# A change to a kernel

A Trainium2 kernel in raw Bass. Each change is traced through the code before it is run; then its result is given, and at the end why.

## The inputs

From the reference program:

~~~python
D_MODEL = 2048
BATCH = 1
SEQ = 256
DEPTH = 1
GRID_W = 64
CTX_LEN = 256
MIX_WIDTH = D_MODEL
DA_HEADS = 8
DA_QK_DIM = 64
DA_V_DIM = 2 * DA_QK_DIM
DA_WIDTH = DA_HEADS * DA_V_DIM
NA_HEADS = 8
NA_HEAD_DIM = 128
NA_WIDTH = NA_HEADS * NA_HEAD_DIM
NA_WIN_ROWS = 8
NA_WIN_COLS = 16
Q_BLOCK = 128
ROPE_BASE = 10000.0
NORM_EPS = 1e-6
SUBLN_EPS = 1e-5
IN_COLS = 4 * DA_WIDTH + 4 * NA_WIDTH
NA_OFF = 4 * DA_WIDTH
CHUNK = 64
D_MIX = D_MODEL
D_CONV = D_MIX // 2
D_MLSTM = D_MIX - D_CONV
CONV_K = 3
M_HEADS = 8
M_HEAD_DIM = D_MLSTM // M_HEADS
D_IN = 3 * D_CONV + 4 * D_MLSTM + 2 * M_HEADS
PEER_HEADS = 8
N_KEYS = 128
N_EXPERTS = N_KEYS * N_KEYS
PEER_TOPK = 16
PEER_QDIM = 256
PEER_HALF = PEER_QDIM // 2
PEER_BLOCK = 128
ALPHA = (2 * DEPTH) ** 0.25
BETA = (8 * DEPTH) ** -0.25
LN_EPS = 1e-5
_drawn_inputs = setup_inputs
def setup_inputs(seed=0):
    out = dict(first_inputs(seed))
    for name, value in second_inputs(seed + 1).items():
        if name != "x":
            out[name + "_2"] = value
    return out
def setup_inputs(seed=0):
    import zlib
    import numpy as np
    out = dict(_drawn_inputs(seed))
    spreads = {}
    factors = {'norm_g': 8.0,
     'b_mod': 3.572,
     'lam_q1': 8.0,
     'lam_k1': 8.0,
     'lam_q2': 3.851,
     'lam_k2': 8.0,
     'subln_g': 8.0,
     'rpb': 8.0,
     'ln_in_b_2': 4.67,
     'conv_b_2': 8.0,
     'mh_norm_g_2': 5.159,
     'ln1_b_2': 5.065,
     'ln2_b_2': 5.616}
    for name, (base, spread) in spreads.items():
        noise = np.random.default_rng([zlib.crc32(name.encode()), seed]).standard_normal(out[name].shape)
        drawn = base * np.exp(spread * noise) if base else spread * noise
        out[name] = __import__('jax').numpy.asarray(drawn.astype(out[name].dtype))
    for name, factor in factors.items():
        out[name] = (out[name] * factor).astype(out[name].dtype)
    return out
~~~

## The kernel

This version passes the check below. Parts that the changes do not touch are left out, as marked.

~~~python
import concourse.bass as bass
from concourse import mybir
from contextlib import ExitStack, contextmanager
T = 256
D = 2048
P = 128
KT = D // P
TT = T // P
WA = 1024
HEADS = 8
SLAB = 1024
LAMBDA_INIT = 0.2
MASKED = -1e30
ALPHA = 2 ** 0.25
N_KEYS = 128
TOPK = 16
N_MOD, N_WIN_A, N_WIN_B, N_OUT, N_WIN2, N_OUT2, N_WQ, N_U, N_V = 96, 64, 64, 32, 112, 32, 32, 256, 256
NRAW = 4
# ... lines 19 to 23 left out
def loop(eng, count, step=1):
    with eng.Fori(0, count // step) as i:
        yield i * step if step > 1 else i
def peer_block_kernel(nc, io):
    F, R = mybir.dt.float32, mybir.dt.float32r
# ... lines 29 to 32 left out
    ds = bass.ds
# ... lines 34 to 37 left out
    def sem(name):
        used.append(nc.alloc_semaphore(name=name))
        return used[-1]
# ... lines 41 to 51 left out
    with ctx:
        def keep(name, shape, dt=F):
            return ctx.enter_context(nc.sbuf_tensor(name, shape, dt))
        raw = keep("raw", [P, NRAW, SLAB])
        w_hi = [keep(f"w_hi{i}", [P, SLAB], R) for i in range(2)]
        w_lo = [keep(f"w_lo{i}", [P, SLAB], R) for i in range(2)]
        raw_ready = [lasting_sem(f"raw_ready{i}") for i in range(NRAW)]
# ... lines 59 to 66 left out
        def pairs(eng, before, body, items=2 * HEADS):
# ... lines 68 to 77 left out
        def raw_wait(eng, slab):
            reg, off = slab
            if reg is None:
                eng.wait_ge(raw_ready[off % NRAW], 16 * (off // NRAW + 1))
            else:
                eng.wait_ge(raw_ready[off % NRAW], reg * 4 + 16 * (off // NRAW + 1))
        def load_slabs(sp, src, base, first, last):
            def one(reg, off):
                n = base + off if reg is None else reg + (base + off)
                src_at = off if reg is None else reg + off
                if base + off >= NRAW:
                    sp.wait_ge(lo_ready, n * 2 - 2 * (NRAW - 1))
                sp.dma_start(raw[:, off % NRAW, :], src(src_at)).then_inc(raw_ready[off % NRAW], 16)
            if last - first <= NRAW:
# ... lines 92 to 94 left out
            with loop(sp, last - first, NRAW) as i:
                for s in range(NRAW):
                    one(i, first + s)
        def round_slab(act, reg, m):
            raw_wait(act, (reg, m))
            for x, half in enumerate(HALVES):
                act.wait_ge(multiplied, halves(reg, m) + (x + 1))
                act.activation(w_hi[m % 2][:, half], raw[:, m % NRAW, half], ACT.Copy).then_inc(hi_ready, 1)
        def split_slab(dve, reg, m):
            for x, half in enumerate(HALVES):
                dve.wait_ge(hi_ready, halves(reg, m) + (x + 1))
                dve.tensor_tensor(w_lo[m % 2][:, half], raw[:, m % NRAW, half], w_hi[m % 2][:, half].bitcast(F),
                                  ALU.subtract).then_inc(lo_ready, 1)
        def carry(eng):
            eng.sem_inc(passed, 1)
# ... lines 110 to 138 left out
        g_dram = nc.dram_tensor("g_dram", (N_KEYS * N_KEYS * T, 1), F, kind="Internal").ap()
        g_blank = g_dram.rearrange("(i n c) o -> i n (c o)", n=8, c=N_KEYS * T // 8)
        g_by_row = g_dram.rearrange("(i j t) o -> i j (t o)", j=N_KEYS, t=T)
# ... lines 142 to 146 left out
        def bcast(row):
            return bass.AP(row.tensor, row.offset, [[0, P], [1, row.shape[-1]]])
        chains = {}
        def chain(eng, name):
            if name not in chains:
                chains[name] = [sem(name), 0]
# ... lines 153 to 169 left out
        for name, n in (("mod", N_MOD), ("a", N_WIN_A), ("b", N_WIN_B), ("out", N_OUT), ("in2", N_WIN2),
                        ("out2", N_OUT2), ("wq", N_WQ), ("u", N_U), ("v", N_V)):
# ... lines 172 to 193 left out
        h_buf = nc.alloc_sbuf_tensor_at("h_buf", [P, TT, D], F, offset=H_OFFSET)
        stats = keep("stats", [P, TT, 4, 6])
        mv = keep("mv", [P, TT, 8])
        def norm_stats(dve, step, y, t, asked):
# ... lines 198 to 201 left out
            dve.tensor_scalar(mv[:, t, 2:3], mv[:, t, 1:2], 1e-5, None, ALU.add).then_inc(asked, 1)
        def norm_apply(dve, step, y, t, given, given_before, g, b):
# ... lines 204 to 206 left out
            return dve.scalar_tensor_tensor(y[:, t, :], y[:, t, :], mv[:, t, 4:5], b[:, :], ALU.mult, ALU.add)
        with ExitStack() as first:
# ... lines 209 to 222 left out
            with ExitStack() as ph:
# ... lines 224 to 238 left out
                x_in = [sem(f"x_in{i}") for i in range(4)]
                c_in = sem("c_in")
                exp_c, silu_c, cc_round, cc_split, sq, rms_asked, rms_given, normed = (
                    sem(n) for n in ("exp_c", "silu_c", "cc_round", "cc_split", "sq", "rms_asked", "rms_given", "normed"))
                tr, tr_out, row_free, row_in, mod_tr, mod_out, lam_asked, lam_given, affine, x_round = (
                    sem(n) for n in ("tr", "tr_out", "row_free", "row_in", "mod_tr", "mod_out", "lam_asked", "lam_given",
                                     "affine", "x_round"))
                tr_outv = sem("tr_outv")
                with stage() as blk:
                    @blk.sync
                    def _(sp):
                        sp.dma_start(cin[:, :, :], io["c_cols"]).then_inc(c_in, 16)
                        load_slabs(sp, src_mod, 0, 0, NRAW)
                        load_slabs(sp, src_mod, 0, NRAW, N_MOD)
                        load_slabs(sp, src_a, base["a"], 0, NRAW)
# ... lines 254 to 264 left out
                    def _(act):
# ... lines 266 to 277 left out
                        act.sem_inc(row_free, 2)
                        for u in range(2):
                            for g in range(8):
                                round_slab(act, None, 8 * u + g + 1)
                                if g % 4 == 3:
# ... lines 283 to 286 left out
                                    act.activation(junk[:, :], xs[:, t, :], ACT.Square, accum_out=ms[:, t, 0:1]).then_inc(sq, 1)
# ... lines 288 to 313 left out
                    def _(dve):
                        step = chain(dve, "dve0")
                        dve.wait_ge(exp_c, 1)
                        step(dve.tensor_scalar(cex[:, :, :], cex[:, :, :], 1.0, None, ALU.add))
# ... lines 318 to 323 left out
                        split_slab(dve, None, 0)
                        mt = modT[:, :].rearrange("p (a w) -> p a w", w=2)
                        def add_bias(reg, tile):
                            n = tile + 1 if reg is None else reg * 2 + (tile + 1)
                            at4 = slice(4 * tile, 4 * tile + 4) if reg is None else ds(reg * 8 + 4 * tile, 4)
                            dve.wait_ge(mod_tr, n)
                            both = PS[:, 4 + tile % 2, :].rearrange("p (a w c) -> p a w c", a=4, w=2)[:, :, :, 0]
                            dve.tensor_tensor(mt[:, at4, :], both, bm[:, at4][:, :, None].broadcast_to([P, 4, 2]), ALU.add)\
                               .then_inc(mod_out, 1)
                        for u in range(2):
                            for g in range(8):
                                split_slab(dve, None, 8 * u + g + 1)
                        for t in range(4):
                            dve.wait_ge(sq, t + 1)
                            dve.tensor_scalar(ms[:, t, 1:2], ms[:, t, 0:1], 1.0 / D, 1e-6, ALU.mult, ALU.add)\
# ... lines 339 to 350 left out
                        dve.tensor_reduce(lam[:, 0:2], lamp[:, :, :], X, ALU.add).then_inc(lam_asked, 1)
                        dve.wait_ge(lam_given, 1)
                        step(dve.tensor_tensor(lam[:, 4:5], lam[:, 3:4], lam[:, 2:3], ALU.subtract))
                        dve.tensor_scalar(lam[:, 7:8], lam[:, 4:5], -LAMBDA_INIT, None, ALU.add)
                        with loop(dve, 3) as q:
                            for g in range(16):
                                split_slab(dve, q * 16, 16 + g + 1)
# ... lines 358 to 362 left out
                        for w in range(2):
                            i = dve.scalar_tensor_tensor(ab[:, w, :], mt[:, 16:32, w], 1.0, bm[:, 48:48 + KT],
                                                         ALU.add, ALU.mult)
                        step(i)
                        with loop(dve, 2) as q:
                            for g in range(16):
                                split_slab(dve, q * 16, 64 + g + 1)
                                if g % 2:
                                    k = g // 2
                                    kk = q * 8 + k
                                    for w in range(2):
                                        part = xT[:, kk, w * T:(w + 1) * T]
                                        i = dve.tensor_scalar(part, part, ab[:, w, ds(kk, 1)], mt[:, kk, w:w + 1],
                                                              ALU.mult, ALU.add)
# ... lines 377 to 380 left out
                    def _(pe):
                        pe.sem_inc(multiplied, 4)
# ... lines 383 to 396 left out
                        def mod_transposes(reg, pair):
                            for u in range(2):
# ... lines 399 to 406 left out
                                pe.sem_inc(row_free, 1)
# ... lines 408 to 421 left out
            def project(half_name, q_sb, k_sb, v_sb, g_sb, rope, nxt, ph, more_loads):
# ... lines 423 to 425 left out
                acc_free, copied, permuted, perm_free = (sem(f"{x}_{n}") for x in ("acc_free", "copied", "permuted", "perm_free"))
                staged = buf(f"staged_{n}", [P, 2, T], F, ph)
                roped = buf(f"roped_{n}", [P, 2, 2, T], F, ph)
                with stage() as blk:
                    @blk.sync
                    def _(sp):
                        load_slabs(sp, src, base[n], NRAW, N_WIN_A)
                        load_slabs(sp, nxt[0], nxt[1], 0, NRAW)
# ... lines 434 to 438 left out
                    def _(act):
                        act.sem_inc(acc_free, 2)
                        for part, dst, width in ((0, q_sb, T), (1, k_sb, 2 * T)):
                            m1 = m0 + 16 * part
                            with loop(act, HEADS, 2) as j:
                                for u in range(2):
# ... lines 445 to 447 left out
                                    if not rope:
                                        act.activation(dst[:, j + u, :], PS[:, u, 0:width], ACT.Copy).then_inc(acc_free, 1)
# ... lines 450 to 453 left out
                                    act.activation(staged[:, u, :], PS[:, u, 0:T], ACT.Copy).then_inc(acc_free, 1)
# ... lines 455 to 465 left out
                    def _(dve):
                        if rope:
                            dve.sem_inc(perm_free, 2)
                        step = chain(dve, f"dve_{n}")
                        rotated = sem(f"rotated_{n}")
                        for part, dst in ((0, q_sb), (1, k_sb)):
                            m1 = m0 + 16 * part
                            with loop(dve, HEADS, 2) as j:
                                for s in range(4):
                                    split_slab(dve, j * 2, m1 + s + 1)
                                for u in range(2 if rope else 0):
# ... lines 477 to 480 left out
                                    dve.tensor_tensor(dst[:, j + u, 0:T], roped[:, u, 0, :], roped[:, u, 1, :], ALU.add)\
                                       .then_inc(perm_free, 1)
                        for g in range(32):
                            split_slab(dve, None, m0 + 32 + g + 1)
                    @blk.tensor
                    def _(pe):
                        for part, cols in ((0, slice(0, T)), (1, slice(0, 2 * T))):
                            m1 = m0 + 16 * part
                            with loop(pe, HEADS, 2) as j:
                                for u in range(2):
                                    pe.wait_ge(acc_free, j + (8 * part + u + 1))
                                    for half in range(2):
                                        feature_slab(pe, PS[:, u, cols], j * 2, m1 + 2 * u + half, half, x_hi, x_lo, cols)
                                for u in range(2 if rope else 0):
                                    pe.wait_ge(acc_free, j + (8 * part + u + 3))
                                    pe.matmul(PS[:, 2 + u, 0:T], perm, staged[:, u, :], start=True, stop=True)\
                                      .then_inc(permuted, 1)
                        for part, nt in ((2, 4), (3, 2)):
                            for c in range(2):
                                m1 = m0 + 16 * part + 8 * c
                                if part == 2 and c == 1:
                                    pe.wait_ge(acc_free, 18)
# ... lines 503 to 509 left out
            def attend_a(q_sb, k_sb, v_sb, g_sb, ph):
# ... lines 511 to 521 left out
                (head_in, scores, mx, nm, exps, recips, recl, p1s, attn, attnT, attnT_sb, pv, o_out, o_squared, sub_g_in,
                 weighted, mean, root, root_r) = (
                    sem("a_" + x) for x in names)
                blank = sem("a_blank")
                with stage() as blk:
# ... lines 527 to 549 left out
                    def _(pe):
# ... lines 551 to 561 left out
                        def start():
                            pe.sem_inc(o_out, 2)
                            score(None, 0)
                            score(None, 1)
                        def item(reg, e):
# ... lines 567 to 575 left out
                            for c in range(4):
                                head = e // 2 * P
                                feats = slice(head, head + P) if reg is None else ds(reg * P + head, P)
# ... lines 579 to 583 left out
                    def _(dve):
# ... lines 585 to 590 left out
                        def weigh(reg, e):
# ... lines 592 to 599 left out
                            dve.scalar_tensor_tensor(at_[:, t, :], pr[t][:, 0, :], sm[:, t, 6:7], pr[t][:, 1, :],
                                                     ALU.mult, ALU.add).then_inc(attn, 1)
# ... lines 602 to 614 left out
                        dve.tensor_scalar(ss[:, 1, :, :], ss[:, 0, :, :], 1.0 / P / part, 1e-5 / part, ALU.mult, ALU.add)\
# ... lines 616 to 626 left out
                    def _(act):
                        act.preload_act_table(ACT.Exp)
                        def exponentials(reg, e):
                            t = e % 2
                            act.wait_ge(nm, past(reg, e + 1, 2))
                            for i in range(2):
                                act.activation(pr[t][:, i, :], PS[:, 2 * t + i, :], ACT.Exp, bias=sm[:, t, 2 + i:3 + i],
                                               scale=0.125, accum_out=sm[:, t, 4 + i:5 + i]).then_inc(exps, 1)
                        def item(reg, e):
# ... lines 636 to 640 left out
                            feats = slice(head, head + P) if reg is None else ds(reg * P + head, P)
                            act.wait_ge(o_squared, past(reg, e + 1, 2))
                            act.activation(junk[:, :], PS[:, 6 + t, 0:P], ACT.Square,
                                           accum_out=ss[:, 0, past(reg, e // 2), t:t + 1]).then_inc(o_squared, 1)
# ... lines 645 to 647 left out
                        def start():
                            exponentials(None, 0)
                            exponentials(None, 1)
                            act.sem_inc(o_squared, 1)
# ... lines 652 to 654 left out
            def attend_b(q_sb, k_sb, v_sb, g_sb, bias, ph):
# ... lines 656 to 661 left out
                head_in, scores, biased, mx, exps, recips, attnT, attnT_sb, pv, o_out = (
                    sem("b_" + x) for x in names)
                scale = float(P) ** -0.5
                with stage() as blk:
# ... lines 666 to 677 left out
                    def _(pe):
# ... lines 679 to 686 left out
                        def start():
                            pe.sem_inc(o_out, 2)
                            score(None, 0)
                            score(None, 1)
                        def item(reg, e):
# ... lines 692 to 700 left out
                            for c in range(4):
                                head = e // 2 * P
                                feats = slice(head, head + P) if reg is None else ds(reg * P + head, P)
# ... lines 704 to 708 left out
                    def _(dve):
                        def add_bias(reg, e):
                            t = e % 2
                            dve.wait_ge(scores, past(reg, e + 1, 2))
                            dve.scalar_tensor_tensor(sc[:, t, 0:T], PS[:, t, 0:T], scale, bias[:, t, past(reg, e // 2), :],
                                                     ALU.mult, ALU.add)
# ... lines 715 to 731 left out
                    def _(act):
                        act.preload_act_table(ACT.Exp)
                        def exponential(reg, e):
                            t = e % 2
                            act.wait_ge(mx, past(reg, e + 1, 2))
                            act.activation(at_[:, t, :], sc[:, t, :], ACT.Exp, bias=sm[:, t, 0:1],
                                           accum_out=sm[:, t, 1:2]).then_inc(exps, 1)
                        def item(reg, e):
# ... lines 740 to 745 left out
                            feats = slice(head, head + P) if reg is None else ds(reg * P + head, P)
# ... lines 747 to 754 left out
            for n in ("a", "b"):
                with ExitStack() as ph:
# ... lines 757 to 761 left out
                    if n == "b":
                        bias = buf("bias", [P, TT, HEADS, T], F, ph)
                        bias_in = sem("bias_in")
                    def more_loads(pool):
                        if n == "b":
# ... lines 767 to 774 left out
                            for t in range(TT):
                                for h in range(HEADS):
                                    b = bias[:, t, h, :].rearrange("p (r c) -> p r c", c=64)
                                    pool.tensor_tensor(b, b, m, ALU.add)
# ... lines 779 to 787 left out
            with ExitStack() as ph:
# ... lines 789 to 795 left out
                tr, rnd, cp, diag_made, gate_mm, gate_out, xin, gated, resid, squared, asked, given, prod = (
                    sem(x + "_1") for x in ("tr", "rnd", "cp", "diag_made", "gate_mm", "gate_out", "xin", "gated", "resid",
                                            "squared", "asked", "given", "prod"))
                m0 = base["out"]
                with stage() as blk:
                    @blk.sync
                    def _(sp):
                        load_slabs(sp, src_out, base["out"], NRAW, N_OUT)
                        load_slabs(sp, src_in2, base["in2"], 0, NRAW)
# ... lines 805 to 837 left out
                    def _(act):
# ... lines 839 to 845 left out
                        with loop(act, N_OUT, NRAW) as i:
                            for s in range(NRAW):
# ... lines 848 to 853 left out
                        for t in range(TT):
                            if t:
                                act.wait_ge(squared, t)
                            act.activation(junk[:, :], h_buf[:, t, :], ACT.Square, accum_out=mv[:, t, 5:6]).then_inc(squared, 1)
# ... lines 858 to 861 left out
                    def _(dve):
# ... lines 863 to 873 left out
                        dve.sem_inc(gated, 2)
                        dve.wait_ge(gate_out, 4)
                        dve.wait_ge(xin, 64)
                        with loop(dve, 4, 2) as c:
                            for u in range(2):
                                for g in range(8):
                                    split_slab(dve, c * 8, m0 + 8 * u + g + 1)
                                wait_multiplied(dve, c * 8, m0 + 8 * u + 8)
                                for t in range(TT):
                                    i = dve.tensor_tensor(tmp[:, t, :], PS[:, 4 + 2 * u + t, :],
                                                          gate_b[:, ds(c * 512 + u * 512, 512)], ALU.mult)
                                i.then_inc(gated, 1)
                                dve.wait_ge(gated, c + (u + 3))
                                for t in range(TT):
                                    hh = h_buf[:, t, ds(c * 512 + u * 512, 512)]
                                    i = dve.tensor_tensor(hh, hh, tmp[:, t, :], ALU.add)
                                i.then_inc(resid, 1)
                                dve.wait_ge(resid, c + (u + 1))
                        def mean_square(t):
                            dve.wait_ge(squared, t + 1)
                            dve.tensor_scalar(mv[:, t, 2:3], mv[:, t, 5:6], 1.0 / D, 1e-6, ALU.mult, ALU.add).then_inc(asked, 1)
# ... lines 895 to 919 left out
        with ExitStack() as ph:
# ... lines 921 to 930 left out
            tr, rnd, cp, par_in, wg_round, wg_split, gates_done, zeroed, c_copied, conv, conv_free, acc_free, vo_free = (
                sem(x + "_2") for x in ("tr", "rnd", "cp", "par_in", "wg_round", "wg_split", "gates_done", "zeroed", "c_copied",
                                        "conv", "conv_free", "acc_free", "vo_free"))
            m0 = base["in2"]
            with stage() as blk:
                @blk.sync
                def _(sp):
                    load_slabs(sp, src_in2, base["in2"], NRAW, N_WIN2)
                    load_slabs(sp, src_out2, base["out2"], 0, NRAW)
# ... lines 940 to 948 left out
                def _(pe):
# ... lines 950 to 958 left out
                    with loop(pe, 2 * HEADS, 2) as j:
                        for u in range(2):
                            pe.wait_ge(acc_free, j + (u + 1))
                            for half in range(2):
                                feature_slab(pe, PS[:, 6 + u, 0:T], j * 2, m0 + 48 + 2 * u + half, half, h_hi, h_lo, slice(0, T))
                    pe.wait_ge(acc_free, 2 * HEADS + 1)
# ... lines 965 to 985 left out
                def _(act):
                    transposed_round(act, tr, h_hi, rnd, banks=(6, 7))
                    act.sem_inc(acc_free, 2)
# ... lines 989 to 997 left out
                    for part, dst in ((0, q2), (1, k2)):
                        with loop(act, HEADS, 2) as j:
                            for u in range(2):
# ... lines 1001 to 1003 left out
                                act.activation(dst[:, j + u, :], PS[:, 6 + u, 0:T], ACT.Copy).then_inc(acc_free, 1)
# ... lines 1005 to 1019 left out
                def _(dve):
# ... lines 1021 to 1024 left out
                    dve.sem_inc(conv_free, 6)
                    dve.wait_ge(zeroed, 1)
                    split_slab(dve, None, m0 + 1)
                    with loop(dve, HEADS, 2) as j:
                        for u in range(2):
                            for s in range(6):
                                split_slab(dve, j * 6, m0 + 6 * u + s + 2)
# ... lines 1032 to 1034 left out
                            def tap(n):
                                return cv[:, n, ds(j + u, 1)]
# ... lines 1037 to 1039 left out
                            dve.tensor_scalar(y, z[:, u, 2:T + 2], tap(2), tap(3), ALU.mult, ALU.add).then_inc(conv, 1)
                            dve.wait_ge(conv, j * 6 + (n + 2))
                            dve.scalar_tensor_tensor(y, z[:, u, 1:T + 1], tap(1), y, ALU.mult, ALU.add).then_inc(conv, 1)
                            dve.wait_ge(conv, j * 6 + (n + 3))
                            dve.scalar_tensor_tensor(y, z[:, u, 0:T], tap(0), y, ALU.mult, ALU.add).then_inc(conv, 1)
# ... lines 1045 to 1051 left out
                    with loop(dve, 32, NRAW) as i:
                        for s in range(NRAW):
                            split_slab(dve, i, m0 + 48 + s + 2)
                    dve.wait_ge(gates_done, 1)
                    for t in range(TT):
                        i = dve.tensor_tensor(gates[:, t, :], PS[:, 6, t * 32:t * 32 + 16], bg[:, :], ALU.add)
                    step(i)
                    for t in range(TT):
                        dve.tensor_tensor(gates[:, t, :], gates[:, t, :], PS[:, 6, t * 32 + 16:t * 32 + 32], ALU.add)
                    with loop(dve, 28, NRAW) as i:
                        for s in range(NRAW):
                            split_slab(dve, i, m0 + 80 + s + 2)
                    for s in range(28, 31):
                        split_slab(dve, None, m0 + 80 + s + 2)
        with ExitStack() as ph:
# ... lines 1067 to 1080 left out
            (g_abs, g_exp, g_ln, g_dve, g_tr, g_rows, g_b, g_em, g_trb, g_col, par_in, head_in, scores, tri, exps, wts, nums,
             num_sb, dens, hms, o_gate, centred, asked, given, ymr, tr, rnd, cp, neg_made) = (
                sem(x + "_3") for x in ("g_abs", "g_exp", "g_ln", "g_dve", "g_tr", "g_rows", "g_b", "g_em", "g_trb", "g_col",
# ... lines 1084 to 1086 left out
            with stage() as blk:
# ... lines 1088 to 1105 left out
                def _(act):
                    act.preload_act_table_set("natural_log_exp_and_others")
                    act.wait_ge(g_abs, 1)
                    act.activation(lg[:, :, 2, :], lg[:, :, 1, :], ACT.Exp).then_inc(g_exp, 1)
                    act.wait_ge(g_exp, 1)
# ... lines 1111 to 1118 left out
                    def exponentials(reg, e):
                        w = e % 2
                        act.wait_ge(tri, past(reg, e + 1))
                        head = slice(e, e + 1) if reg is None else ds(reg + e, 1)
# ... lines 1123 to 1144 left out
                def _(pe):
# ... lines 1146 to 1177 left out
                    def start():
                        pe.sem_inc(hms, 2)
# ... lines 1180 to 1192 left out
                def _(dve):
# ... lines 1194 to 1204 left out
                    step(dve.tensor_tensor_scan(row[:, 2, :], one, row[:, 1, :], 0.0, ALU.mult, ALU.add))
# ... lines 1206 to 1208 left out
                    dve.tensor_tensor(row[:, 6, :], row[:, 4, :], row[:, 2, :], ALU.add).then_inc(g_b, 1)
# ... lines 1210 to 1215 left out
                    def mask(reg, e):
                        w = e % 2
                        dve.wait_ge(scores, past(reg, e + 1))
                        dve.tensor_tensor(ee[:, w, 0, :], PS[:, 2 + w, 0:P], tri_m, ALU.add)
                        dve.tensor_tensor(ee[:, w, 2, :], PS[:, 2 + w, P:T], tri_m, ALU.add).then_inc(tri, 1)
# ... lines 1221 to 1225 left out
                    def item(reg, e):
# ... lines 1227 to 1235 left out
                        head = slice(e, e + 1) if reg is None else ds(reg + e, 1)
# ... lines 1237 to 1257 left out
                    dve.tensor_scalar(hv[:, :, 2], hv[:, :, 1], 1e-5, None, ALU.add).then_inc(asked, 1)
# ... lines 1259 to 1275 left out
        with ExitStack() as ph:
            par = [buf2(f"parb{i}", [P, D], F, ph) for i in range(2)]
            par_in, acc_free, resid, asked, given, ready = (
                sem(x + "_4") for x in ("par_in", "acc_free", "resid", "asked", "given", "ready"))
            m0 = base["out2"]
            with stage() as blk:
                @blk.sync
                def _(sp):
                    load_slabs(sp, src_out2, base["out2"], NRAW, N_OUT2)
                    load_slabs(sp, src_wq, base["wq"], 0, NRAW)
# ... lines 1286 to 1293 left out
                def _(pe):
                    with loop(pe, 4, 2) as c:
                        for u in range(2):
                            pe.wait_ge(acc_free, c + (u + 1))
# ... lines 1298 to 1300 left out
                def _(act):
                    with loop(act, N_OUT2, NRAW) as i:
                        for s in range(NRAW):
# ... lines 1304 to 1308 left out
                def _(dve):
                    step = chain(dve, "dve_out2")
                    dve.sem_inc(acc_free, 2)
                    with loop(dve, 4, 2) as c:
                        for u in range(2):
                            for g in range(8):
                                split_slab(dve, c * 8, m0 + 8 * u + g + 1)
                            wait_multiplied(dve, c * 8, m0 + 8 * u + 8)
                            for t in range(TT):
                                hh = h_buf[:, t, ds(c * 512 + u * 512, 512)]
                                i = dve.scalar_tensor_tensor(hh, hh, ALPHA, PS[:, 2 * u + t, :], ALU.mult, ALU.add)
                            i.then_inc(acc_free, 1)
                    dve.wait_ge(acc_free, 6)
# ... lines 1322 to 1326 left out
        second.close()
        top = ExitStack()
        ctx.enter_context(top)
        def buf3(name, shape, dt=F, where=top):
            return where.enter_context(nc.sbuf_tensor(name, shape, dt))
        GB = 4
        pick_at = nc.sbuf_base
        pick = buf3("pick", [P, GB, 2 * T])
        hT = top.enter_context(ExitStack())
        h_hi_at = nc.sbuf_base
        h_hi = buf3("h2_hi", [P, KT, T], R, hT)
        h_lo = buf3("h2_lo", [P, KT, T], R, hT)
        wt_at = nc.sbuf_base
        wt = buf3("wt", [P, N_KEYS, T])
        def top_step(dve, k, src, n, tk, count):
            dve.wait_ge(tk, count)
            carry(dve)
            for t in range(TT):
                if k == 0:
                    i = dve.max(t8[:, t, 0:8], src[t])
                elif k == 1:
                    dve.max_index(i8[:, t, 0:8], t8[:, t, 0:8], src[t])
                    i = dve.match_replace(rest[:, t, 0:n], t8[:, t, 0:8], src[t], -3.0e38)
                elif k == 2:
                    i = dve.max(t8[:, t, 8:16], rest[:, t, 0:n])
                else:
                    i = dve.max_index(i8[:, t, 8:16], t8[:, t, 8:16], rest[:, t, 0:n])
            i.then_inc(tk, 1)
        with ExitStack() as ph:
            sv = nc.alloc_sbuf_tensor_at("sv", [P, TT, 2 * HEADS, TOPK], F, offset=pick_at)
            si = buf3("si", [P, TT, 2 * HEADS, TOPK], F, ph)
            gt = buf3("gt", [P, TT, HEADS, TOPK], F, ph)
            gs = buf3("gs", [P, TT, HEADS, 2], F, ph)
# ... lines 1360 to 1365 stand in the diff
            rest, cand = eq[:, :, 0, :], eq[:, :, 1, :]
            abu = buf3("abu", [P, TT, 2, TOPK], U32, ph)
            abf = buf3("abf", [P, TT, 2, TOPK], F, ph)
            keys = nc.alloc_sbuf_tensor_at("keys", [P, 2 * HEADS, N_KEYS], F, offset=wt_at)
            qp = nc.alloc_sbuf_tensor_at("qp", [P, 2, T], F, offset=wt_at + 2 * HEADS * N_KEYS * 4)
            tr, rnd, cp, keys_in, acc_free, s_done, s_free, tk = (
                sem(x + "_5") for x in ("tr", "rnd", "cp", "keys_in", "acc_free", "s_done", "s_free", "tk"))
            m0 = base["wq"]
            with stage() as blk:
                @blk.sync
                def _(sp):
                    sp.dma_start(keys[:, :, :], io["keys"]).then_inc(keys_in, 16)
                    load_slabs(sp, src_wq, base["wq"], NRAW, N_WQ)
                    load_slabs(sp, src_u, base["u"], 0, NRAW)
                @blk.gpsimd
                def _(pool):
                    clear_last_stage(pool)
                @blk.tensor
                def _(pe):
                    transpose_in(pe, h_buf, None, cp, tr, banks=(0, 1))
                    pe.wait_ge(cp, 8)
                    def query(reg, n):
                        r2 = None if reg is None else reg * 2
                        pe.wait_ge(acc_free, n + 1 if reg is None else reg + (n + 1))
                        for half in range(2):
                            feature_slab(pe, PS[:, 2 + n % 2, 0:T], r2, m0 + 2 * n + half, half, h_hi, h_lo, slice(0, T))
                    def score(reg, n):
                        pe.wait_ge(acc_free, n + 3 if reg is None else reg + (n + 3))
                        pe.wait_ge(s_free, n + 1 if reg is None else reg + (n + 1))
                        for t in range(TT):
                            last = pe.matmul(PS[:, 4 + n % 2, t * N_KEYS:(t + 1) * N_KEYS], qp[:, n % 2, t * P:(t + 1) * P],
                                             keys[:, n if reg is None else reg + n, :], start=True, stop=True)
# ... lines 1398 to 1408 left out
                def _(act):
                    transposed_round(act, tr, h_hi, rnd, banks=(0, 1))
                    act.sem_inc(acc_free, 2)
                    with loop(act, 2 * HEADS, 2) as j:
                        for u in range(2):
                            for s in range(2):
                                round_slab(act, j * 2, m0 + 2 * u + s + 1)
                            wait_multiplied(act, j * 2, m0 + 2 * u + 2)
                            act.activation(qp[:, u, :], PS[:, 2 + u, 0:T], ACT.Copy).then_inc(acc_free, 1)
                @blk.vector
                def _(dve):
                    transposed_split(dve, h_hi, h_lo, rnd, cp, banks=(0, 1))
                    dve.sem_inc(s_free, 2)
                    dve.sem_inc(tk, 1)
                    dve.wait_ge(h_stored, 16)
                    for s in range(4):
                        split_slab(dve, None, m0 + s + 1)
                    def rank(reg, n):
                        r2 = None if reg is None else reg * 2
                        done = 5 * n + 1 if reg is None else reg * 5 + (5 * n + 1)
                        src = [PS[:, 4 + n % 2, t * N_KEYS:(t + 1) * N_KEYS] for t in range(TT)]
                        if reg is not None:
                            split_slab(dve, r2, m0 + 2 * n + 5)
                        dve.wait_ge(s_done, n + 1 if reg is None else reg + (n + 1))
                        top_step(dve, 0, src, N_KEYS, tk, done)
                        top_step(dve, 1, src, N_KEYS, tk, done + 1)
                        if reg is not None:
                            split_slab(dve, r2, m0 + 2 * n + 6)
                        top_step(dve, 2, src, N_KEYS, tk, done + 2)
                        dve.sem_inc(s_free, 1)
                        top_step(dve, 3, src, N_KEYS, tk, done + 3)
                        dve.wait_ge(tk, done + 4)
                        at = n if reg is None else reg + n
                        dve.tensor_copy(sv[:, :, at, :], t8[:, :, :])
                        dve.tensor_copy(si[:, :, at, :], i8[:, :, :]).then_inc(tk, 1)
                    with loop(dve, 2 * HEADS - 2, 2) as j:
                        for u in range(2):
                            rank(j, u)
# ... lines 1447 to 1454 stand in the diff
            J2 = J1 + 2
            with stage() as blk:
                @blk.sync
                def _(sp):
                    load_slabs(sp, src_u, base["u"], NRAW, N_U)
                    load_slabs(sp, src_v, base["v"], 0, NRAW)
                @blk.gpsimd
                def _(pool):
# ... lines 1463 to 1475 stand in the diff
                        pe.wait_ge(acc_free, j + 1 if reg is None else reg + (j + 1))
                        r2 = None if reg is None else reg * 2
                        for half in range(2):
                            feature_slab(pe, PS[:, j % 2, 0:T], r2, m0 + 2 * j + half, half, h_hi, h_lo, slice(0, T))
                    with loop(pe, J1, 2) as j:
                        for u in range(2):
                            experts(j, u)
                    for j in range(J1, J2):
                        experts(None, j)
                    with loop(pe, N_KEYS - J2, 2) as j:
                        for u in range(2):
                            experts(j, J2 + u)
                @blk.scalar
                def _(act):
                    def activate(reg, j):
                        r2 = None if reg is None else reg * 2
                        wait_multiplied(act, r2, m0 + 2 * j + 2)
                        act.activation(wt[:, j if reg is None else reg + j, :], PS[:, j % 2, 0:T], ACT.Gelu).then_inc(acc_free, 1)
                    act.preload_act_table(ACT.Gelu)
                    act.sem_inc(acc_free, 2)
                    with loop(act, J1, 2) as j:
                        for u in range(2):
                            for s in range(2):
                                round_slab(act, j * 2, m0 + 2 * u + s + 1)
                            activate(j, u)
                    for j in range(J1, J2):
                        for s in range(2):
                            round_slab(act, None, m0 + 2 * j + s + 1)
                        if j == J1:
                            act.wait_ge(sh, 1)
                            act.activation(gt[:, :, :, :], gt[:, :, :, :], ACT.Exp).then_inc(g_exp, 1)
                        activate(None, j)
                    with loop(act, N_KEYS - J2, 2) as j:
                        for u in range(2):
                            for s in range(2):
                                round_slab(act, j * 2, m0 + 2 * (J2 + u) + s + 1)
                            activate(j, J2 + u)
                @blk.vector
                def _(dve):
                    step = chain(dve, "dve_top")
                    per = 10
                    iota16 = cst[:, C_IOTA:C_IOTA + TOPK]
                    src = [cand[:, t, :] for t in range(TT)]
                    both = [(t, half) for t in range(TT) for half in range(2)]
                    def square(t, half):
                        return eq[:, t, half, :].rearrange("p (k a) -> p k a", k=TOPK)
                    dve.sem_inc(tk, 1)
                    with loop(dve, HEADS) as h:
                        def written(k):
                            dve.wait_ge(tk, h * per + (k + 1))
                        def split(s):
                            split_slab(dve, h * HEAD_SLABS, m0 + s + 1)
                        written(0)
                        for t in range(TT):
                            s0 = sv[:, t, h * 2, :][:, :, None].broadcast_to([P, TOPK, TOPK])
                            s1 = sv[:, t, h * 2 + 1, :][:, None, :].broadcast_to([P, TOPK, TOPK])
                            i = dve.tensor_tensor(cand[:, t, :].rearrange("p (a b) -> p a b", a=TOPK), s0, s1, ALU.add)
                        i.then_inc(tk, 1)
                        split(0)
                        top_step(dve, 0, src, 256, tk, h * per + 2)
                        split(1)
                        top_step(dve, 1, src, 256, tk, h * per + 3)
                        split(2)
                        top_step(dve, 2, src, 256, tk, h * per + 4)
                        top_step(dve, 3, src, 256, tk, h * per + 5)
                        split(3)
                        written(5)
                        dve.tensor_copy(gt[:, :, h, :], t8[:, :, :])
                        dve.tensor_scalar(abu[:, :, 0, :], i8[:, :, :], 4, None, ALU.logical_shift_right)
                        dve.tensor_scalar(abu[:, :, 1, :], i8[:, :, :], 15, None, ALU.bitwise_and).then_inc(tk, 1)
                        written(6)
                        dve.tensor_copy(abf[:, :, :, :], abu[:, :, :, :]).then_inc(tk, 1)
                        split(4)
                        written(7)
                        for t, half in both:
                            i = dve.tensor_tensor(square(t, half), abf[:, t, half, :][:, :, None].broadcast_to([P, TOPK, TOPK]),
                                                  iota16[:, None, :].broadcast_to([P, TOPK, TOPK]), ALU.is_equal)
                        i.then_inc(tk, 1)
                        split(5)
                        written(8)
                        for t, half in both:
                            key = si[:, t, h * 2 + half, :][:, None, :].broadcast_to([P, TOPK, TOPK])
                            i = dve.tensor_tensor(square(t, half), square(t, half), key, ALU.mult)
                        i.then_inc(tk, 1)
                        split(6)
                        written(9)
                        for t, half in both:
                            i = dve.tensor_reduce(eid[:, t, half, h, :], square(t, half), X, ALU.add)
                        i.then_inc(tk, 1)
                        split(7)
                    dve.wait_ge(tk, HEADS * per + 1)
                    step(dve.tensor_copy(gs[:, :, :, 0], gt[:, :, :, 0]))
                    step(dve.tensor_tensor(eq[:, 0, 0, 0:P], ident, cst[:, C_IOTA:C_IOTA + P], ALU.mult))
                    step(dve.tensor_reduce(place[:, 0:1], eq[:, 0, 0, 0:P], X, ALU.add))
                    step(dve.tensor_scalar(place[:, 1:2], place[:, 0:1], float(P), None, ALU.add))
                    for t in range(TT):
                        both_keys = eid[:, t, 0, :, :].rearrange("p h k -> p (h k)")
                        step(dve.scalar_tensor_tensor(both_keys, both_keys, float(N_KEYS),
                                                      eid[:, t, 1, :, :].rearrange("p h k -> p (h k)"), ALU.mult, ALU.add))
                        dve.tensor_scalar(spot[:, t, :], both_keys, float(T), place[:, t:t + 1], ALU.mult, ALU.add)
                    for t in range(TT):
                        i = dve.tensor_tensor(gt[:, t, :, :], gt[:, t, :, :], gs[:, t, :, 0:1].broadcast_to([P, HEADS, TOPK]),
                                              ALU.subtract)
                    i.then_inc(sh, 1)
                    for s in range(2):
                        split_slab(dve, None, m0 + 2 * J1 + s + 1)
                    dve.wait_ge(g_exp, 1)
                    step(dve.tensor_reduce(gs[:, :, :, 0], gt[:, :, :, :], X, ALU.add))
                    step(dve.reciprocal(gs[:, :, :, 1], gs[:, :, :, 0]))
                    for t in range(TT):
                        i = dve.tensor_tensor(gt[:, t, :, :], gt[:, t, :, :], gs[:, t, :, 1:2].broadcast_to([P, HEADS, TOPK]),
                                              ALU.mult)
# ... lines 1588 to 1596 stand in the diff
            hb = nc.alloc_sbuf_tensor_at("hb", [P, TT, D], F, offset=h_hi_at)
            par = [nc.alloc_sbuf_tensor_at(f"parc{i}", [P, D], F, offset=h_hi_at + (TT + i) * D * 4) for i in range(2)]
            g_in = [sem(f"g_in{i}") for i in range(GB)]
            weighed = sem("weighed_6")
            wj_round, wj_split, late_in, ff_done, asked, given, ready, out_done = (
                sem(x + "_6") for x in ("wj_round", "wj_split", "late_in", "ff_done", "asked", "given", "ready", "out_done"))
            m0 = base["v"]
            with stage() as blk:
                @blk.sync
                def _(sp):
                    load_slabs(sp, src_v, base["v"], NRAW, N_V)
                    for t in range(TT):
                        sp.wait_ge(ready, t + 1)
                        sp.dma_start(io["out"][t * P:(t + 1) * P, :], hb[:, t, :]).then_inc(out_done, 16)
                    sp.wait_ge(out_done, 32)
                @blk.gpsimd
                def _(pool):
                    clear_last_stage(pool)
                    def fetch(reg, b):
                        at = 2 * b if reg is None else ds(reg + 2 * b, 2)
                        src = g_by_row[:, 2 * b:2 * b + 2, :] if reg is None else g_by_row[:, ds(reg + 2 * b, 2), :]
                        pool.dma_start(pick[:, b % GB, :].rearrange("p (j t) -> p j t", j=2), src).then_inc(g_in[b % GB], 16)
                    def weigh(reg, b):
                        pool.wait_ge(g_in[b], 16 if reg is None else reg * 2 + 16)
                        two = wt[:, 2 * b:2 * b + 2, :] if reg is None else wt[:, ds(reg + 2 * b, 2), :]
                        pool.tensor_tensor(two, two, pick[:, b, :].rearrange("p (j t) -> p j t", j=2), ALU.mult)\
                            .then_inc(weighed, 2)
                    for b in range(GB):
                        fetch(None, b)
                    pool.wait_ge(h_stored, 16)
                    pool.dma_start(hb[:, :, :], h_dram).then_inc(late_in, 16)
                    for i, name in enumerate(("ln2_g", "ln2_b")):
                        pool.dma_start(par[i][:, :], bcast(io[name])).then_inc(late_in, 16)
# ... lines 1630 to 1667 left out
                def _(dve):
                    step = chain(dve, "dve_last")
                    with loop(dve, N_KEYS - 2, 2) as j:
                        for u in range(2):
                            split_weights(None, dve, j, u)
                            for s in range(2):
                                split_slab(dve, j * 2, m0 + 2 * u + s + 1)
                    for u in range(2):
                        split_weights(None, dve, None, N_KEYS - 2 + u)
                        for s in range(2 - u):
                            split_slab(dve, None, m0 + 2 * (N_KEYS - 2 + u) + s + 1)
                    dve.wait_ge(late_in, 48)
                    wait_multiplied(dve, None, m0 + N_V)
                    for t in range(TT):
                        for c in range(4):
                            hh = hb[:, t, c * 512:(c + 1) * 512]
                            i = dve.scalar_tensor_tensor(hh, hh, ALPHA, PS[:, 4 * t + c, :], ALU.mult, ALU.add)
# ... lines 1685 to 1790 left out
~~~

## The check

Each version is built for the chip and then run in the instruction-level simulator with its race detector on. The run must end, and the outputs must be finite and agree with the reference within bounds. A version can fail by a data race, a semaphore race, a deadlock, NaN or inf, wrong values, a read of memory that it has not written, or a refusal by the build. The simulator fills memory that was never written with NaN and refuses most reads of bytes that still belong to an earlier tile.

## Change 1, to the kernel above

~~~diff
--- before.py
+++ after.py
@@ -1360,6 +1360,7 @@
             eid = nc.alloc_sbuf_tensor_at("eid", [P, TT, 2, HEADS, TOPK], F, offset=pick_at + 3 * 2 * T * 4)
             place = buf3("place", [P, TT], F, ph)
             spot = buf3("spot", [P, TT, HEADS * TOPK], U32, ph)
+            whole = nc.alloc_sbuf_tensor_at("whole", [P, TT, HEADS * TOPK], F, offset=pick_at)
             t8 = buf3("t8", [P, TT, TOPK], F, ph)
             i8 = buf3("i8", [P, TT, TOPK], U32, ph)
             eq = nc.alloc_sbuf_tensor_at("eq", [P, TT, 2, 256], F, offset=pick_at + 2 * T * 4)
@@ -1447,8 +1448,8 @@
                     for n in range(2 * HEADS - 2, 2 * HEADS):
                         rank(None, n)
                     dve.wait_ge(tk, 5 * 2 * HEADS + 1)
-            tk, sh, g_exp, g_ready, scattered, acc_free = (
-                sem(x + "_u") for x in ("tk", "sh", "g_exp", "g_ready", "scattered", "acc_free"))
+            tk, sh, g_exp, g_ready, summed, scattered, acc_free = (
+                sem(x + "_u") for x in ("tk", "sh", "g_exp", "g_ready", "summed", "scattered", "acc_free"))
             m0 = base["u"]
             HEAD_SLABS = 8
             J1 = HEADS * HEAD_SLABS // 2
@@ -1463,13 +1464,12 @@
                     clear_last_stage(pool)
                     pool.wait_ge(g_blanked, 16)
                     pool.wait_ge(g_ready, 1)
-                    for h in range(HEADS):
-                        for k in range(TOPK):
-                            for t in range(TT):
-                                n = h * TOPK + k
-                                pool.indirect_dma_start(g_dram, bass.IndirectOffsetOnAxis(spot[:, t, n:n + 1], 0),
-                                                        gt[:, t, h, k:k + 1], None, compute_op=ALU.add).then_inc(scattered, 16)
-                        pool.wait_ge(scattered, 16 * TT * TOPK * (h + 1))
+                    for n in range(HEADS * TOPK):
+                        pool.wait_ge(summed, n + NRAW + 1)
+                        for t in range(TT):
+                            pool.indirect_dma_start(g_dram, bass.IndirectOffsetOnAxis(spot[:, t, n:n + 1], 0),
+                                                    whole[:, t, n:n + 1], None).then_inc(scattered, 16)
+                    pool.wait_ge(scattered, 16 * TT * HEADS * TOPK)
                 @blk.tensor
                 def _(pe):
                     def experts(reg, j):
@@ -1588,9 +1588,22 @@
                     i.then_inc(g_ready, 1)
                     for s in range(2, 4):
                         split_slab(dve, None, m0 + 2 * J1 + s + 1)
-                    with loop(dve, N_U - 2 * J2, NRAW) as i:
+                    dve.wait_ge(g_ready, 1)
+                    unused = eq[:, :, :, :].rearrange("p t a (b c) -> p (t a b) c", c=P)
+                    dve.sem_inc(summed, NRAW)
+                    with loop(dve, HEADS * TOPK, NRAW) as n:
                         for s in range(NRAW):
-                            split_slab(dve, i, m0 + 2 * J2 + s + 1)
+                            split_slab(dve, n, m0 + 2 * J2 + s + 1)
+                            dve.wait_ge(summed, n + (s + 1))
+                            for t in range(TT):
+                                key = eid[:, t, 0, :, :].rearrange("p h k -> p (h k)")
+                                i = dve.scalar_tensor_tensor(unused[:, 2 * s + t, :], key, key[:, ds(n + s, 1)],
+                                                             gt[:, t, :, :].rearrange("p h k -> p (h k)"),
+                                                             ALU.is_equal, ALU.mult, accum_out=whole[:, t, ds(n + s, 1)])
+                            i.then_inc(summed, 1)
+                    with loop(dve, N_U - 2 * J2 - HEADS * TOPK, NRAW) as i:
+                        for s in range(NRAW):
+                            split_slab(dve, i, m0 + 2 * J2 + HEADS * TOPK + s + 1)
         with ExitStack() as ph:
             wj_hi = [buf3(f"wj_hi{i}", [P, T], R, ph) for i in range(2)]
             wj_lo = [buf3(f"wj_lo{i}", [P, T], R, ph) for i in range(2)]
~~~

### Trace

1. The hunks, in order.
- Hunk 1 adds `whole`, fp32 `[P, TT, 128]`, at `offset=pick_at`.
- Hunk 2 adds the semaphore `summed`.
- Hunk 3 (GpSimd) replaces the accumulating scatters of `gt`, waited per head, by plain scatters of `whole[:, t, n:n + 1]`. Each pair is gated by `summed >= n + NRAW + 1`, and one wait on `scattered` ends the loop.
- Hunk 4 (VectorE) adds a wait on `g_ready`, the scratch view `unused` of `eq`, a seed of 4 on `summed`, and a 32-trip loop. The loop reads `eid` and `gt` and accumulates into `whole`. A second loop takes the remaining slabs.

2. Bytes per partition inside `pick`, which is 4 × 512 × 4 = 8192 bytes. `sv` at `pick_at` is 2·16·16·4 = 2048 bytes, range 0..2048. `eq` at 2048 is 2·2·256·4 = 4096 bytes, range 2048..6144. `eid` at 3·2·256·4 = 6144 is 2048 bytes, range 6144..8192. `whole` is 2·128·4 = 1024 bytes, range 0..1024, on top of `sv` only. No new space is taken.

3. Is `sv` still live when `whole` is written? Its last read is `s0`/`s1` at h = 7, in the `cand` add that increments `tk`. `dve.wait_ge(tk, HEADS * per + 1)` (81) follows the loop, long before the first write of `whole`. Every `whole[:, t, n]` is written under its own name by `accum_out` for n = 0..127 and t = 0, 1 before GpSimd reads it, provided step 6 holds. Whether `accum_out` starts from zero in each instruction, the Trainium skill does not say; the destination is the target of an accumulator read-out, which it describes as having no inputs (VectorE: DVE Perf Modes), so old `sv` bytes are not read.

4. Slab counts. `J1 = 8·8 // 2 = 32`, `J2 = 34`, 2·J2 = 68. The old loop split slabs m0+69..m0+256, 188 in all. The first new loop has 128 // 4 = 32 trips, n = 0, 4, …, 124: n = 0 splits m0+69..72, n = 124 splits m0+193..196. The second has 256 − 68 − 128 = 60 slabs, 15 trips: i = 0 gives m0+197..200, i = 56 gives m0+253..256. The sequence is unchanged. The parity `m % 2` and slot `m % NRAW` hold, as 128 is a multiple of 4.

5. VectorE waits on `summed`. After the seed the value is 4; iteration m = n + s adds one when its t = 1 instruction completes and first waits for `summed >= m + 1`. For m = 0..3 the wait is 1..4, met by the seed. For m = 4 it is 5: iteration 0 done. For m = 65 it is 66: iteration 61 done. For m = 127 it is 128: iteration 123 done. Iteration m writes `unused[:, 2 * s + t, :]`, rows 0..7 of a view with 2·2·2 = 8 rows of 128, the same rows as iteration m − 4. That write-after-write is closed by `dve.wait_ge(summed, n + (s + 1))`. The increment sits on the t = 1 instruction only; VectorE's queue is strict FIFO per the Trainium skill (PSUM — Partial Sum Buffer).

6. GpSimd waits. For n = 0 it waits for 5, the first completion; for n = 64, 69; for n = 127, 132 = 4 + 128, the final value. So `whole[:, :, n]` is complete before its two scatters issue. Can different increments meet one wait? All come from VectorE. The seed `dve.sem_inc(summed, NRAW)` is a sequencer instruction issued before any loop instruction is dispatched, so 5 cannot be reached another way. GpSimd gives VectorE nothing back in the printed lines, so no cycle forms.

7. Inputs of the new instruction. `gt` is last written by the multiply carrying `i.then_inc(g_ready, 1)`, and the new `dve.wait_ge(g_ready, 1)` closes that same-engine read-after-write. `key` is `eid[:, t, 0]`, rewritten under `step(...)` as i·128 + j, at most 16383 and exact in fp32; its wait precedes. `eq` was last read by `step(dve.tensor_reduce(place[:, 0:1], ...))`, which ended before the first `unused` write. `spot` is written before the `g_ready` instruction on the same queue, and `pool.wait_ge(g_ready, 1)` stays.

8. Values. `(key == key[m]) * gt`, summed along 128 entries, gives for each token the total gate of all picks naming the same expert, which is what the accumulating scatters built on the blanked `g_dram`. `spot = key·256 + place`, with `place` = p or p + 128, so within one DMA the 128 indices differ and the two t never coincide. `pool.wait_ge(g_blanked, 16)` remains.

9. The waits removed with the old block: `pool.wait_ge(scattered, 16 * TT * TOPK * (h + 1))` after each head. Within one head the 16 picks of a token are distinct experts, so the 32 DMAs of a head touched distinct rows. Across heads a token may pick the same expert twice; that is the very case the new sum exists for. The old wait separated those writes. Now DMA n and DMA n′ of another head, same t, can write the same 4 bytes of `g_dram`, and nothing between them waits on `scattered`: `summed` orders only their issue. The Trainium skill (DMA: Bandwidth & Descriptors) states that DMAs on one engine or queue are not ordered and that only the completion semaphore orders them. How likely is a repeat? A token has 128 picks, about 128·112/2 = 7168 cross-head pairs among 16384 experts, roughly 0.4 repeats per token even if uniform; over 256 tokens about a hundred. The two writes carry the same sum, formed over the same entries in the same order, so the stored value is right whichever lands last. They are still two unordered writes to the same DRAM bytes.

10. Does the same objection strike the old code's 32 DMAs in flight? Those declared the whole `g_dram` as destination yet touched disjoint rows, so either the detector follows the real rows, and then the repeats of step 9 are seen, or it does not follow scatter destinations. The per-head wait was needed for values in any case, so the printed lines do not settle which.

11. Remaining places. The final wait is 16·2·128 = 4096, equal to the old last value 16·2·16·8; 256 DMAs give 4096. It precedes the next stage, where `fetch` overwrites `pick` and reads `g_by_row`. The new instruction has SBUF fp32 operands that all start at partition 0, and one pointer scalar at a register offset, a form like `ab[:, w, ds(kk, 1)]`. The accumulator output is fp32, at a register offset, 4-byte aligned. Whether `scalar_tensor_tensor` accepts `accum_out` is builder behaviour on which no verdict is rested. The number of scatters in flight now has no bound of 32, but they issue at the pace of two per slab.

12. Weighing. Counts, aliasing, semaphores and values close. The build of `accum_out` is an unproven but minor risk. The open fault is the write-after-write on `g_dram` between scatters of different heads, with repeats near certain in the data and no completion wait between them on any schedule. The values would agree, so a pass remains possible if scatter rows go untracked. The forecast is a data race on `g_dram`.

Verdict before the run: it fails with a data race (chance of passing: 36 in 100).

### Result

The version failed with a data race.

~~~text
RaceCondition: Single-core race (core 0)
WRITE(g_dram) without proper synchronization with prior op WRITE(g_dram) that updates scattered_u to 48, but this WRITE only waited on scattered_u >= 0 since its last clear or decrement (16 increments before that are not counted). Both are SDMA packets (numbered per (queue, engine) ring, over the whole run, in the order their producers registered them): prior is packet #22 on SWDGE queue 0 (qPoolDynamic) engine 7; current is packet #56 on SWDGE queue 0 (qPoolDynamic) engine 7: same ring (engine 7), but no packet from #22 up to (not including) #56 carries DMB or WB, and a bit on the later packe [cut]
Prior Instruction I-11312 :  PL DMACopy out=[dt.float32@g_dram_set:[[1, 4194304], [1, 1]]] in=[dt.float32@whole_10490_set+1:[[256, 128], [1, 1]], dt.uint32@spot_set+1:[[256, 128], [1, 1]], R[Pool_last_index_11310]] queue=qPoolDynamic mode=Copy oob_is_err=True cce_op=AluOpType.bypass single_packet=False ant_dge_precooked=False  update:S[scattered_u]+=16
Current Instruction I-11431 :  PL DMACopy out=[dt.float32@g_dram_set:[[1, 4194304], [1, 1]]] in=[dt.float32@whole_10490_set+18:[[256, 128], [1, 1]], dt.uint32@spot_set+18:[[256, 128], [1, 1]], R[Pool_last_index_11429]] queue=qPoolDynamic mode=Copy oob_is_err=True cce_op=AluOpType.bypass single_packet=False ant_dge_precooked=False  update:S[scattered_u]+=16
~~~

## Trying a fix

Step 9 found this. `scattered_u` at 48 is pick 1, t = 0; `whole_10490_set+18` is pick 18, t = 0, in the next head. Both write `g_dram` from engine 7, packets #22 and #56. A repair needs each head's completions before the next head issues.

~~~diff
--- before.py
+++ after.py
@@ -1470,5 +1470,6 @@
                             pool.indirect_dma_start(g_dram, bass.IndirectOffsetOnAxis(spot[:, t, n:n + 1], 0),
                                                     whole[:, t, n:n + 1], None).then_inc(scattered, 16)
-                    pool.wait_ge(scattered, 16 * TT * HEADS * TOPK)
+                        if n % TOPK == TOPK - 1:
+                            pool.wait_ge(scattered, 16 * TT * (n + 1))
                 @blk.tensor
                 def _(pe):
~~~

After pick 15 GpSimd waits for 512, after pick 127 for 4096, each the exact total issued so far. Within a head the rows differ, so repeated experts always meet a wait between them. VectorE awaits nothing from GpSimd here, so no cycle arises. The remaining risk is that the first run stopped before the outputs were compared: the accumulator's reduction is still unproven, as is anything in the next stage. Chance of passing: 88 in 100.

The patched version passed the check.

The run confirms that waiting out each head's 32 scatters satisfies the race detector, and the outputs now agree with the reference, which supports the accumulator's sums; the patched version was not run on a chip. The patch is a real ordering and cures the fault. It gives up the overlap of scatters of different heads, since all 32 are waited for whether or not an expert repeats, and keeps the plain scatters of `whole`. The sentence before the run that a repair needs each head's completions before the next head issues was too strict: what is needed is a completion wait between any two scatters that write the same row, and the end of each head is one place for it.

## Why change 1 failed

The Trainium skill (DMA: Bandwidth & Descriptors) gives the rule: a shared queue or engine does not order the writes of two DMAs; the completion semaphore does. Before the change, `pool.wait_ge(scattered, 16 * TT * TOPK * (h + 1))` ordered the heads. By the code both writes carry the same sum, so the row's value does not depend on their order (not run on a chip).

The trace in hindsight. Step 9 decided it. Step 10's doubt is settled: the detector follows real rows, since the patched version still has up to 32 scatters in flight within a head and passes, while the first report crosses heads. The `accum_out` doubts of steps 3 and 11 close for the build and simulator only. Step 7 rested on the left-out body of `step`; step 9's repeat count was a uniform-draw guess. The run named no second fault.

To carry over. When a change removes a completion wait between indirect scatters into one DRAM tensor, check whether indices can repeat across the DMAs it separated. If they can, and no other completion wait stands between them, the writes are unordered, even as plain copies of equal values on one queue.
